# A change to a kernel

A Trainium2 kernel in raw Bass. Each change is traced through the code before it is run; then its result is given, and at the end why.

## The inputs

From the reference program:

~~~python
D_MODEL = 2048
BATCH = 1
SEQ = 512
DEPTH = 1
DEC_BATCH = 8
DEC_SEQ = 1
PAST_LEN = 4096
PAGE_SIZE = 128
A_HEADS = 8
A_KV_HEADS = 2
A_HEAD_DIM = 128
A_WIDTH = A_HEADS * A_HEAD_DIM
IDX_HEADS = 16
IDX_DIM = 64
TOPK_MAX = 256
Q_BLOCK = 128
B_HEADS = 8
B_KDIM = 128
B_VDIM = 128
B_WIDTH = B_HEADS * B_VDIM
CONV_W = 4
CONV_DIM = 2 * B_HEADS * B_KDIM + B_WIDTH
GDN_CHUNK = 64
NORM_EPS = 1e-6
_SPLIT_SIZES = (A_WIDTH, A_KV_HEADS * A_HEAD_DIM, A_KV_HEADS * A_HEAD_DIM, IDX_HEADS * IDX_DIM, IDX_DIM, IDX_HEADS, A_WIDTH,
                CONV_DIM, B_HEADS, B_HEADS, B_WIDTH, D_MODEL, D_MODEL)
N_IN = sum(_SPLIT_SIZES)
kernel_name = 'dsa_gdn_parallel_hybrid_step'
_drawn_inputs = setup_inputs
def setup_inputs(seed: int = 0) -> dict:
    key = jax.random.key(seed)
    ks = jax.random.split(key, 24)
    f32 = jnp.float32
    n_pages = PAST_LEN // PAGE_SIZE
    n_used = DEC_BATCH * n_pages
    n_pool = n_used + max(1, n_used // 4)
    def nrm(k, shape, s=1.0):
        return jax.random.normal(k, shape, f32) * s
    x_prompt = nrm(ks[0], (BATCH, SEQ, D_MODEL))
    x_sample = nrm(ks[1], (DEC_BATCH, DEC_SEQ, D_MODEL))
    cache_k = nrm(ks[2], (DEPTH, n_pool, PAGE_SIZE, A_KV_HEADS, A_HEAD_DIM))
    cache_v = nrm(ks[3], (DEPTH, n_pool, PAGE_SIZE, A_KV_HEADS, A_HEAD_DIM))
    cache_kidx = nrm(ks[4], (DEPTH, n_pool, PAGE_SIZE, IDX_DIM))
    state_conv = nrm(ks[5], (DEPTH, DEC_BATCH, CONV_W - 1, CONV_DIM))
    state_ssm = nrm(ks[6], (DEPTH, DEC_BATCH, B_HEADS, B_KDIM, B_VDIM), 0.05)
    page_table = jax.random.permutation(ks[7], n_pool)[:n_used].reshape(DEC_BATCH, n_pages).astype(jnp.int32)
    pre_norm = 1.0 + nrm(ks[8], (DEPTH, D_MODEL), 0.02)
    post_norm = 1.0 + nrm(ks[9], (DEPTH, D_MODEL), 0.02)
    w_in = nrm(ks[10], (DEPTH, D_MODEL, N_IN), D_MODEL ** -0.5)
    idx_k_norm = 1.0 + nrm(ks[11], (DEPTH, IDX_DIM), 0.02)
    conv_w = nrm(ks[12], (DEPTH, CONV_W, CONV_DIM), CONV_W ** -0.5)
    a_log = jnp.log(jax.random.uniform(ks[13], (DEPTH, B_HEADS), f32, 1.0, 16.0))
    dt = jnp.exp(jax.random.uniform(ks[14], (DEPTH, B_HEADS), f32, math.log(1e-3), math.log(1e-1)))
    dt_bias = dt + jnp.log(-jnp.expm1(-dt))
    gdn_norm = 1.0 + nrm(ks[15], (DEPTH, B_VDIM), 0.02)
    w_pa = nrm(ks[16], (DEPTH, A_WIDTH, D_MODEL), A_WIDTH ** -0.5)
    w_pb = nrm(ks[17], (DEPTH, B_WIDTH, D_MODEL), B_WIDTH ** -0.5)
    w_o = nrm(ks[18], (DEPTH, D_MODEL, D_MODEL), D_MODEL ** -0.5)
    return {'x_prompt': x_prompt, 'x_sample': x_sample, 'cache_k': cache_k, 'cache_v': cache_v,
            'cache_kidx': cache_kidx, 'state_conv': state_conv, 'state_ssm': state_ssm, 'page_table': page_table,
            'pre_norm': pre_norm, 'post_norm': post_norm, 'w_in': w_in, 'idx_k_norm': idx_k_norm, 'conv_w': conv_w,
            'a_log': a_log, 'dt_bias': dt_bias, 'gdn_norm': gdn_norm, 'w_pa': w_pa, 'w_pb': w_pb, 'w_o': w_o}
def setup_inputs(seed=0):
    import zlib
    import numpy as np
    out = dict(_drawn_inputs(seed))
    spreads = {}
    factors = {}
    for name, (base, spread) in spreads.items():
        noise = np.random.default_rng([zlib.crc32(name.encode()), seed]).standard_normal(out[name].shape)
        drawn = base * np.exp(spread * noise) if base else spread * noise
        out[name] = __import__('jax').numpy.asarray(drawn.astype(out[name].dtype))
    for name, factor in factors.items():
        out[name] = (out[name] * factor).astype(out[name].dtype)
    return out
~~~

## The kernel

This version passes the check below. Parts that the changes do not touch are left out, as marked.

~~~python
from contextlib import ExitStack
import concourse.bass as bass
from concourse import mybir
ALU = mybir.AluOpType
ACT = mybir.ActivationFunctionType
F32 = mybir.dt.float32
BF16 = mybir.dt.bfloat16
F16 = mybir.dt.float16
I32 = mybir.dt.int32
U32 = mybir.dt.uint32
AX = mybir.AxisListType.X
P = 128
D = 2048
KT = D // P
NP = 512
NS = 8
T = NP + NS
HALF = T // 2
TT = NP // P
TOK = [P] * TT + [NS]
HD = 128
# ... lines 22 to 24 left out
BH = 8
# ... lines 26 to 41 left out
C_GA = 7776
# ... lines 43 to 50 stand in the diff
def tok(t):
    return slice(t * P, t * P + TOK[t])
def build(nc, x_prompt, x_sample, cache_k, cache_v, cache_kidx, state_conv, state_ssm, page_table, pre_norm,
          post_norm, w_in, idx_k_norm, conv_w, a_log, dt_bias, gdn_norm, w_pa, w_pb, w_o,
          y_p, y_s, k_p, v_p, kidx_p, conv_p, ssm_p, k_s, v_s, kidx_s, conv_s, ssm_s):
    with ExitStack() as ctx:
        def sb(name, shape, dt=F32):
            return ctx.enter_context(nc.sbuf_tensor(name, shape, dt))
        def sem(name):
            return ctx.enter_context(nc.semaphore(name))
        hT = sb("hT", [P, KT, 2, T], F16)
        raw = sb("raw", [P, 2, KT, P])
        wsp = sb("wsp", [P, 2, 2, KT, P], F16)
        UA = sb("UA", [P, 20, T])
        UB = sb("UB", [P, 32, T])
# ... lines 66 to 68 left out
        idf = idx[:, :, :].rearrange("p a b -> p (a b)")
        hTf = hT[:, :, :, :].rearrange("p a s b -> p (a s b)").bitcast(F32)
        UA16 = UAf[:, 0:8 * T].bitcast(F16).rearrange("p (k s n) -> p k s n", k=8, s=2)
        UBq16 = UBf[:, U_BQ * T:(U_BQ + 8) * T].bitcast(F16).rearrange("p (k s n) -> p k s n", k=8, s=2)
        mT16 = UBf[:, 16 * T:32 * T].bitcast(F16).rearrange("p (k s n) -> p k s n", k=16, s=2)
        ident = sb("ident", [P, P])
        ones = sb("ones", [P, P])
# ... lines 76 to 79 left out
        stT = sb("stT", [P, 24, 24])
# ... lines 81 to 83 left out
        kIT = sb("kIT", [P, T])
# ... lines 85 to 99 left out
        qm = sb("qm", [P, 1088])
# ... lines 101 to 111 left out
        eps_c = small[:, 40:41]
# ... lines 113 to 119 left out
        def conv_col(j, tile):
            return parT[:, 16 + 24 * j + tile:17 + 24 * j + tile]
# ... lines 122 to 156 left out
        R2 = UAf[:, U_K * T:U_K * T + 4 * T]
        Mb = [R2[:, 512 * i:512 * i + 512].rearrange("p (c n) -> p c n", c=4) for i in range(4)]
        Yt = qm[:, 0:512].rearrange("p (c n) -> p c n", c=4)
        outn = qm[:, 512:1024].rearrange("p (c n) -> p c n", c=4)
        vnf = vn[:, :, :].rearrange("p a b -> p (a b)")
        Di = vnf[:, 0:512].rearrange("p (c n) -> p c n", c=4)
# ... lines 163 to 178 stand in the diff
        Yo = UAf[:, 0:5 * D].rearrange("p (t d) -> p t d", t=5)
# ... lines 180 to 183 left out
        pj = [ctx.enter_context(nc.psum_tensor(f"pj{i}", [P, 2, 512], F32)) for i in range(2)]
        mb = [ctx.enter_context(nc.psum_tensor(f"mb{i}", [P, 512], F32)) for i in range(4)]
        consts = sem("consts")
        par_in, st_in, wa_in = sem("par_in"), sem("st_in"), sem("wa_in")
# ... lines 188 to 198 stand in the diff
        idx_ps, idx_relu, idx_acc, idx_mask = sem("idx_ps"), sem("idx_relu"), sem("idx_acc"), sem("idx_mask")
        off_done, kraw_in = sem("off_done"), [sem("kraw_in0"), sem("kraw_in1")]
        kp_ps, kp_sb, ks_ps, ks_sum = sem("kp_ps"), sem("kp_sb"), sem("ks_ps"), sem("ks_sum")
        cnt_part, cnt_all, srch, topk = sem("cnt_part"), sem("cnt_all"), sem("srch"), sem("topk")
# ... lines 203 to 210 left out
        cv_ps, cv_sb, cv_out, cv_acc, cv_silu, cv_samp = (sem(n) for n in (
            "cv_ps", "cv_sb", "cv_out", "cv_acc", "cv_silu", "cv_samp"))
        nq_sq, nq_ps, nq_rt, nq_done = sem("nq_sq"), sem("nq_ps"), sem("nq_rt"), sem("nq_done")
# ... lines 214 to 216 left out
        g_sq, g_m, g_mt, g_yps = sem("g_sq"), sem("g_m"), sem("g_mt"), sem("g_yps")
        c_ks, c_r, c_vps, c_vn, c_st, c_s, c_o, g_oT, g_out, ssm_out = (sem(n) for n in (
            "c_ks", "c_r", "c_vps", "c_vn", "c_st", "c_s", "c_o", "g_oT", "g_out", "ssm_out"))
        S_in = [sem(f"S_in{i}") for i in range(4)]
        s_kq, s_bc, s_bcs, s_ks, s_vn, s_tps, s_tsb, s_vx, s_op, s_new = (sem(n) for n in (
# ... lines 222 to 227 stand in the diff
            "oT_ps", "oT_sb", "x_back", "y_fin", "y_out"))
        dve_c, act_c, pool_c = sem("dve_c"), sem("act_c"), sem("pool_c")
        def linker(eng, s):
            n = [0]
            def link(ins):
                n[0] += 1
                ins.then_inc(s, 1)
                eng.wait_ge(s, n[0])
            return link
        w_in_v = w_in[0].rearrange("(k p) n -> p k n", p=P)
        pa_v = w_pa[0].rearrange("(k p) n -> p k n", p=P)
        pb_v = w_pb[0].rearrange("(k p) n -> p k n", p=P)
# ... lines 240 to 246 left out
        def _(sp):
# ... lines 248 to 257 left out
            def load(slot, src, dst=None):
                sp.dma_start(raw[:, slot, :, :] if dst is None else dst, src).then_inc(w_in_s[slot], 16)
            def split_free(v):
                sp.wait_ge(w_lo, v)
                sp.sem_inc(waited, 1)
            def in_loads(i, base, col, first=0):
                for u in range(first, 4):
                    split_free(4 * i + (base + u - 1))
                    load(u % 2, w_in_v[:, :, bass.ds(col + P * u + 4 * P * i, P)])
# ... lines 267 to 269 left out
            with sp.Fori(1, 5) as i:
                in_loads(i, 0, C_Q)
            with sp.Fori(0, 8) as i:
                in_loads(i, L_C, C_ZA)
# ... lines 274 to 288 stand in the diff
                    load(u % 2, o_v[:, :, bass.ds(P * u + 4 * P * i, P)])
            sp.wait_ge(y_evac, 32)
            sp.wait_ge(proj_done, G_F)
# ... lines 292 to 397 left out
        def _(pe):
# ... lines 399 to 408 left out
            for t in range(5):
                n = TOK[t]
                pe.wait_ge(x_scaled, t + 1)
                for q in range(4):
                    e = 4 * t + q
                    if e >= 4:
                        pe.wait_ge(xT_sb, e - 3)
# ... lines 416 to 424 stand in the diff
                    for e, (xs, ws) in enumerate(((0, 0), (0, 1), (1, 0))):
                        m = te.matmul(mb[0][0:n, 96 * t:96 * t + 96], hT[:, k, xs, tok(t)], wa16[:, ws, k, :],
                                      start=(k == 0 and e == 0), stop=(k == KT - 1 and e == 2))
            m.then_inc(ab_ps, 1)
            pe.wait_ge(ki_done, 5)
            for t in range(5):
                n = TOK[t]
# ... lines 432 to 445 stand in the diff
                    if not (first and u < 2):
                        pe.wait_ge(proj_evac, 4 * i + (u - 1))
                    project(u % 2, u % 2, hT)
# ... lines 449 to 465 left out
            for n in range(48):
# ... lines 467 to 469 left out
                lo = 64 * (hh % 2)
# ... lines 471 to 590 left out
            for b in range(NS):
                m_ = NS + b
                pe.wait_ge(kv_in[m_ % 3], 32 * (m_ // 3 + 1))
                for n in range(AKV):
                    for half in range(2):
                        c = b * AH + n * GRP
                        m = te.matmul(mb[3][:, c:c + GRP], kv_sel[:, m_ % 3, half, n * HD:n * HD + HD],
# ... lines 598 to 621 stand in the diff
                head_sums(n)
            pe.wait_ge(nq_done, 16)
# ... lines 624 to 627 left out
            for h in range(BH):
# ... lines 629 to 632 left out
                for c in range(TT):
                    te.transpose(mb[0][:, c * P:c * P + P], UB[:, U_BK + h, tok(c)], ident[:, :])
                    te.transpose(mb[1][:, c * P:c * P + P], UB[:, U_BV + h, tok(c)], ident[:, :])
                    te.matmul(mb[3][:, c * P:c * P + P], UB[:, U_BK + h, tok(c)], UB[:, U_BK + h, tok(c)],
                              start=True, stop=True)
# ... lines 638 to 647 stand in the diff
                m.then_inc(g_tr, 1)
                pe.wait_ge(g_nt, 2 * h + 1)
                pe.wait_ge(g_y, 7 * h + 1)
                for s in range(1, 7):
                    M, MT = Mb[2 * ((s - 1) % 2)], Mb[2 * ((s - 1) % 2) + 1]
                    M2 = Mb[2 * (s % 2)]
# ... lines 654 to 670 stand in the diff
                    e = TT * h + c
# ... lines 672 to 679 stand in the diff
                    te.matmul(mb[2][:, c * P:c * P + P], kd[:, c, :], vnew, start=True, stop=True)
                    m = te.matmul(mb[3][:, c * P:c * P + P], atT[:, c, :], vnew, start=True, stop=True)
# ... lines 682 to 691 stand in the diff
            te.matmul(mb[0][:, 64:128], ones[0:NS, :], gsm[0:NS, 3, :], start=True, stop=True)
            te.matmul(mb[0][:, 128:192], ones[:, :], gsm[:, 4, :], start=True, stop=True).then_inc(s_bcs, 1)
# ... lines 694 to 711 left out
                head_sums(n)
# ... lines 713 to 736 stand in the diff
            pe.wait_ge(y_evac, 32)
            def out_T(i, j, first):
                pe.wait_ge(proj_evac, 4 * i + (93 + j))
# ... lines 740 to 760 left out
        def _(act):
# ... lines 762 to 776 left out
            def hi(slot, arrived, freed, i=None):
                act.wait_ge(w_in_s[slot], arrived)
                if freed is not None:
                    act.wait_ge(proj_done, freed)
                sc.activation(wsp[:, slot, 0, :, :].rearrange("p k n -> p (k n)"), raw[:, slot, :, :].rearrange("p k n -> p (k n)"),
                              ACT.Copy, scale=W_SC).then_inc(w_hi, 1)
            hi(0, 16, None)
# ... lines 784 to 790 stand in the diff
                act.wait_ge(x_tmp, e + 1)
                sc.activation(hT[:, 4 * q:4 * q + 4, 0, tok(t)], xtmp[:, e % 2, :, 0:n], ACT.Copy).then_inc(x_hi, 1)
# ... lines 793 to 797 left out
            def evac(dst, pair, done, func=ACT.Copy):
                act.wait_ge(proj_done, done)
                sc.activation(dst.rearrange("p (h n) -> p h n", h=2), pj[pair][:, :, 0:HALF], func, scale=UNSC).then_inc(proj_evac, 1)
            def evac_in(U, i, g0, u0):
                for u in range(4):
                    evac(U[:, bass.ds(4 * i + (u0 + u), 1), :].rearrange("p a b -> p (a b)"), u % 2, 4 * i + (g0 + u + 1))
                    hi(u % 2, 32 * i + 16 * ((g0 + u + 2) // 2 + 1), 4 * i + (g0 + u + 1))
# ... lines 805 to 867 left out
            sc.activation(Ls, Ls, ACT.Exp, bias=cols[0:64, 16:17], scale=A_SCALE, accum_out=cols[0:64, 17:18]).then_inc(s_exp, 1)
            act.wait_ge(sp_ps, 1)
# ... lines 870 to 902 stand in the diff
            link(sc.activation(alog, alog, ACT.Exp))
            sc.activation(gv[:, 2, :].rearrange("p (t h) -> p t h", t=5), ab[:, :, 88:96], ACT.Sigmoid).then_inc(dec_e, 1)
            act.wait_ge(dec_a, 2)
# ... lines 906 to 911 stand in the diff
                act.wait_ge(g_y, 7 * h + 1)
                sc.activation(Mb[1], mb[2][:, :].rearrange("p (c n) -> p c n", c=4), ACT.Copy).then_inc(g_nt, 1)
                act.wait_ge(g_tr, 2 * h + 2)
                sc.activation(atT, pj[0][:, 1, :].rearrange("p (c n) -> p c n", c=4), ACT.Copy).then_inc(g_nt, 1)
# ... lines 916 to 923 stand in the diff
                act.wait_ge(g_oT, h + 1)
# ... lines 925 to 930 stand in the diff
# ... lines 931 to 940 left out
            for q in range(16 + 2):
# ... lines 942 to 947 left out
                if q >= 2:
# ... lines 949 to 951 left out
# ... lines 952 to 984 stand in the diff
# ... lines 985 to 995 left out
        def _(dve):
# ... lines 997 to 1007 left out
            def lo(slot, n):
                dve.wait_ge(w_hi, n)
                ve.scalar_tensor_tensor(out=wsp[:, slot, 1, :, :].rearrange("p k n -> p (k n)"),
                                        in0=raw[:, slot, :, :].rearrange("p k n -> p (k n)"), scalar=W_SC,
                                        in1=wsp[:, slot, 0, :, :].rearrange("p k n -> p (k n)"),
                                        op0=ALU.mult, op1=ALU.subtract).then_inc(w_lo, 1)
# ... lines 1014 to 1023 left out
            dve.wait_ge(parT_sb, 3)
# ... lines 1025 to 1037 stand in the diff
                    ve.tensor_tensor(xtmp[:, e % 2, :, 0:n], mb[q][:, :].rearrange("p (a b) -> p a b", a=4)[:, :, 0:n],
                                     g_pre[:, 4 * q:4 * q + 4].unsqueeze(2).broadcast_to([P, 4, n]), ALU.mult).then_inc(x_tmp, 1)
                    if e:
                        x_lo(e - 1)
# ... lines 1042 to 1051 stand in the diff
            jk = junk[:, 0:5 * ID].rearrange("p (t d) -> p t d", t=5)
# ... lines 1053 to 1263 left out
            for n in range(AKV):
                ve.tensor_tensor(tS[:, :, n * GRP:n * GRP + GRP], tS[:, :, n * GRP:n * GRP + GRP],
                                 UA[:, U_V + n, NP:T].unsqueeze(2).broadcast_to([P, NS, GRP]), ALU.mult)
            link(ve.memset(cols[:, 60:62], 0.0))
# ... lines 1268 to 1298 stand in the diff
            link(ve.tensor_tensor(g3, ab[:, :, 80:88], dtb.unsqueeze(1).broadcast_to([P, 5, BH]), ALU.add))
# ... lines 1300 to 1317 left out
            c4 = "p (c n) -> p c n"
            for h in range(BH):
# ... lines 1320 to 1325 stand in the diff
                dve.wait_ge(g_msk, 2 * h + 1)
# ... lines 1327 to 1332 left out
                ve.tensor_tensor(outn, pj[0][:, 0, :].rearrange(c4, c=4), Di, ALU.mult).then_inc(g_at, 1)
                dve.wait_ge(g_tr, 2 * h + 1)
                ve.tensor_tensor(Yt, mb[2][:, :].rearrange(c4, c=4), ident[:, :].unsqueeze(1).broadcast_to([P, TT, P]),
# ... lines 1336 to 1342 stand in the diff
                for c in range(TT):
                    e = c * BH + h
# ... lines 1345 to 1347 left out
                    else:
# ... lines 1349 to 1354 stand in the diff
                            dve.wait_ge(ssm_out, 16 * h)
                        ve.tensor_copy(Sst, mb[2][:, 0:P]).then_inc(c_s, 1)
                        ve.tensor_copy(outn[:, 0, :], mb[3][:, 0:P]).then_inc(c_o, 1)
                    else:
# ... lines 1359 to 1361 left out
                        ve.scalar_tensor_tensor(out=outn[:, c, :], in0=pj[0][:, 0, c * P:c * P + P], scalar=ecum[:, e:e + 1],
# ... lines 1363 to 1368 stand in the diff
                                 gv[0:NS, src, 32:40].unsqueeze(2).broadcast_to([NS, BH, NS]), id8, ALU.mult)
            kS = UB[:, U_BK:U_BK + 8, NP:T]
# ... lines 1371 to 1400 left out
            for c in range(16):
                dve.wait_ge(z_silu, c + 1)
                dst = UA[:, c, :] if c < 8 else UB[:, U_BQ + c - 8, :]
# ... lines 1404 to 1407 left out
                ve.scalar_tensor_tensor(out=d16[:, 1, :], in0=gtmp, scalar=X_SC, in1=d16[:, 0, :],
                                        op0=ALU.mult, op1=ALU.subtract).then_inc(gated, 1)
                dve.wait_ge(gated, c + 1)
# ... lines 1411 to 1423 stand in the diff
                    dve.wait_ge(mrg, 12 * i + (3 * j + 2))
                    d16 = mT16[:, bass.ds(4 * i + j, 1), :, :]
                    ve.tensor_scalar(d16[:, :, 0, :].rearrange("p a b -> p (a b)"), m1, UNSC * X_SC, None, ALU.mult).then_inc(mrg, 1)
                    dve.wait_ge(mrg, 12 * i + (3 * j + 3))
                    ve.scalar_tensor_tensor(out=d16[:, :, 1, :].rearrange("p a b -> p (a b)"), in0=m1, scalar=UNSC * X_SC,
# ... lines 1429 to 1435 stand in the diff
                for u in range(4):
                    if not (last and u >= 2):
                        lo(u % 2, 4 * i + (L_F + u + 3))
                    dve.wait_ge(oT_ps, 4 * i + (u + 1))
                    col = P * u + 4 * P * i
# ... lines 1441 to 1476 left out
~~~

## The check

Each version is built for the chip and then run in the instruction-level simulator with its race detector on. The run must end, and the outputs must be finite and agree with the reference within bounds. A version can fail by a data race, a semaphore race, a deadlock, NaN or inf, wrong values, a read of memory that it has not written, or a refusal by the build. The simulator fills memory that was never written with NaN and refuses most reads of bytes that still belong to an earlier tile.

## Change 1, to the kernel above

~~~diff
--- before.py
+++ after.py
@@ -43,8 +43,8 @@
 C_GB = 9824
 U_K, U_V, U_QI = 8, 10, 12
 U_BQ, U_BK, U_BV = 8, 16, 24
-G_B, G_C, G_D, G_E, G_F = 0, 20, 52, 60, 124
-L_C, L_D, L_E, L_F = 20, 52, 60, 108
+G_B, G_C, G_D, G_G, G_E, G_F = 0, 20, 52, 60, 76, 124
+L_C, L_D, L_G, L_E, L_F = 20, 52, 60, 76, 108
 W_SC = 256.0
 X_SC = 16.0
 UNSC = 1.0 / (W_SC * X_SC)
@@ -163,16 +163,18 @@
         Sst = vnf[:, 512:640]
         rr = vnf[:, 640:768]
         vnew = vnf[:, 768:896]
-        nsq = idf[:, 0:T]
-        nrm = idf[:, T:2 * T]
-        cvt = idf[:, 2 * T:3 * T]
+        nsq = [idf[:, 0:T], idf[:, 2 * T:3 * T]]
+        nrm = [idf[:, T:2 * T], qm[:, 0:T]]
+        cvt = [idf[:, 2 * T:3 * T], idf[:, T:2 * T]]
+        gate = [kIT[:, :], stT[:, :, :].rearrange("p a b -> p (a b)")[:, 0:T]]
+        gate_d = nc.dram_tensor("gate_a", (KT, P, T), F32).ap()
         Sld = [idf[:, 512 * i:512 * i + 512].rearrange("p (r n) -> p r n", r=4) for i in range(4)]
         vexp = [R2[0:64, 512 * i:512 * i + 512].rearrange("p (r n) -> p r n", r=4) for i in range(2)]
         kns = gv[0:64, 8:12, :].rearrange("p a b -> p (a b)")[:, 0:P]
         kqs = gv[:, 1:5, :].rearrange("p a b -> p (a b)")[:, 0:P].rearrange("p (e t) -> p e t", t=2)
         gtmp = idf[:, 0:T]
         ga_sb = idf[:, 0:T]
-        gb_sb = idf[:, T:2 * T]
+        gb_sb = [idf[:, T:2 * T], qm[:, T:2 * T]]
         m1 = idf[:, 2 * T:3 * T]
         m2b = qm[:, 0:T]
         oT = [idf[:, 0:T], idf[:, T:2 * T]]
@@ -188,11 +190,11 @@
         x_in = [sem(f"x_in{t}") for t in range(5)]
         row_in = sem("row_in")
         w_in_s = [sem(f"w_slot{i}") for i in range(2)]
-        w_hi, w_lo, wa_hi, wa_lo, x_tmp, x_hi = sem("w_hi"), sem("w_lo"), sem("wa_hi"), sem("wa_lo"), sem("x_tmp"), sem("x_hi")
+        w_hi, w_lo, x_tmp, x_hi = sem("w_hi"), sem("w_lo"), sem("x_tmp"), sem("x_hi")
         parT_ps, parT_sb, sq_done, mean_sq, rms, x_scaled = (sem(n) for n in (
             "parT_ps", "parT_sb", "sq_done", "mean_sq", "rms", "x_scaled"))
-        xT_ps, xT_sb, ab_ps, ab_sb, ki_done, kiT_ps, kiT_sb = (sem(n) for n in (
-            "xT_ps", "xT_sb", "ab_ps", "ab_sb", "ki_done", "kiT_ps", "kiT_sb"))
+        xT_sb, ab_ps, ab_sb, ki_done, kiT_ps, kiT_sb = (sem(n) for n in (
+            "xT_sb", "ab_ps", "ab_sb", "ki_done", "kiT_ps", "kiT_sb"))
         proj_done, proj_evac, y_evac = sem("proj_done"), sem("proj_evac"), sem("y_evac")
         kv_ps, kv_sb, kv_out = sem("kv_ps"), sem("kv_sb"), sem("kv_out")
         q_swap, w_x, qw_done = sem("q_swap"), sem("w_x"), sem("qw_done")
@@ -222,6 +224,9 @@
             "s_kq", "s_bc", "s_bcs", "s_ks", "s_vn", "s_tps", "s_tsb", "s_vx", "s_op", "s_new"))
         S_out = [sem(f"S_out{i}") for i in range(4)]
         waited = sem("waited")
+        gate_out = [sem("gate_out0"), sem("gate_out1")]
+        gate_in = [sem("gate_in0"), sem("gate_in1")]
+        gate_sig = sem("gate_sig")
         mrg, g_nt_in = sem("mrg"), sem("g_nt_in")
         z_silu, gated = sem("z_silu"), sem("gated")
         oT_ps, oT_sb, x_back, y_fin, y_out = (sem(n) for n in (
@@ -274,15 +279,29 @@
             with sp.Fori(0, 2) as i:
                 in_loads(i, L_D, C_ZB)
             with sp.Fori(0, 4) as i:
-                for l in range(12):
-                    j, q = divmod(l, 3)
-                    split_free(12 * i + (L_E + l - 1))
+                in_loads(i, L_G, C_GA)
+            def gate_back(n, slot):
+                sp.dma_start(gate[slot].unsqueeze(1), gate_d[bass.ds(n, 1)].rearrange("n p t -> p n t")).then_inc(gate_in[slot], 16)
+            def merge_loads(i, first, last):
+                for j in range(4):
                     col = 4 * P * i + P * j
-                    if q < 2:
-                        load(l % 2, w_in_v[:, :, bass.ds(col + (C_GA, C_GB)[q], P)])
-                    else:
-                        load(l % 2, pa_v[:, :, bass.ds(col, P)], raw[:, l % 2, 0:8, :])
-                        load(l % 2, pb_v[:, :, bass.ds(col, P)], raw[:, l % 2, 8:16, :])
+                    split_free(8 * i + (L_E + 2 * j - 1))
+                    load(0, w_in_v[:, :, bass.ds(col + C_GB, P)])
+                    split_free(8 * i + (L_E + 2 * j))
+                    load(1, pa_v[:, :, bass.ds(col, P)], raw[:, 1, 0:8, :])
+                    load(1, pb_v[:, :, bass.ds(col, P)], raw[:, 1, 8:16, :])
+                    if first and j == 0:
+                        for r in range(2):
+                            sp.wait_ge(gate_out[r], 16 * 8)
+                        gate_back(0, 0)
+                    if not (last and j == 3):
+                        sp.wait_ge(gate_sig, 4 * i + (j + 1))
+                        sp.sem_inc(waited, 1)
+                        gate_back(4 * i + (j + 1), (j + 1) % 2)
+            merge_loads(0, True, False)
+            with sp.Fori(1, 3) as i:
+                merge_loads(i, False, False)
+            merge_loads(3, False, True)
             with sp.Fori(0, 4) as i:
                 for u in range(4):
                     split_free(4 * i + (L_F + u - 1))
@@ -416,9 +435,8 @@
                     for u in range(4):
                         k = 4 * q + u
                         m = te.transpose(mb[q][:, u * P:u * P + n], x_nat[0:n, t, k * P:k * P + P], ident[0:n, 0:n])
-                    m.then_inc(xT_ps, 1)
-            pe.wait_ge(xT_sb, 20)
-            pe.wait_ge(wa_lo, 1)
+                    m.then_inc(parT_ps, 1)
+            pe.wait_ge(xT_sb, 21)
             for t in range(5):
                 n = TOK[t]
                 for k in range(KT):
@@ -432,14 +450,26 @@
                 m = te.transpose(mb[1 + t // 4][:, (t % 4) * P:(t % 4) * P + n], kin[0:n, t, :, :].rearrange("p a b -> p (a b)"),
                                  ident[0:n, 0:n])
             m.then_inc(kiT_ps, 1)
+            def project_step(pair, slot, rhs, k, k0=0, kn=KT):
+                for ws, xs in ((0, 0), (0, 1), (1, 0)):
+                    for half in range(2):
+                        m = te.matmul(pj[pair][:, half, 0:HALF], wsp[:, slot, ws, k0 + k, :],
+                                      rhs[:, k, xs, half * HALF:half * HALF + HALF],
+                                      start=(k == 0 and ws + xs == 0), stop=(k == kn - 1 and ws == 1))
+                if k == kn - 1:
+                    m.then_inc(proj_done, 1)
             def project(pair, slot, rhs, k0=0, kn=KT):
                 for k in range(kn):
-                    for ws, xs in ((0, 0), (0, 1), (1, 0)):
-                        for half in range(2):
-                            m = te.matmul(pj[pair][:, half, 0:HALF], wsp[:, slot, ws, k0 + k, :],
-                                          rhs[:, k, xs, half * HALF:half * HALF + HALF],
-                                          start=(k == 0 and ws + xs == 0), stop=(k == kn - 1 and ws == 1))
-                m.then_inc(proj_done, 1)
+                    project_step(pair, slot, rhs, k, k0, kn)
+            gate_step = [0]
+            def gate_part(n):
+                for x in range(n):
+                    f, k = divmod(gate_step[0], KT)
+                    gate_step[0] += 1
+                    if k == 0:
+                        pe.wait_ge(w_lo, L_G + f + 1)
+                        pe.wait_ge(proj_evac, G_G + f)
+                    project_step(1, f % 2, hT, k)
             def tiles_b(i, first):
                 for u in range(4):
                     pe.wait_ge(w_lo, 4 * i + (u + 1))
@@ -598,24 +628,24 @@
                                       PTs_s[:, half, c:c + GRP], start=(half == 0), stop=(half == 1))
                 m.then_inc(so_ps, 1)
             pe.wait_ge(so_sb, 1)
-            with pe.Fori(0, 2) as i:
-                for u in range(4):
-                    pe.wait_ge(w_lo, 4 * i + (L_D + u + 1))
-                    pe.wait_ge(proj_evac, 4 * i + (G_D + u - 1))
-                    project(u % 2, u % 2, hT)
-            pe.wait_ge(proj_evac, G_E)
             for q in range(6):
                 if q >= 2:
                     pe.wait_ge(cv_sb, q - 1)
                 for u in range(4):
                     m = te.transpose(mb[q % 2][0:11, u * P:u * P + P], UB[:, U_BQ + 4 * q + u, NP - 3:T], ident[:, :])
                 m.then_inc(cv_ps, 1)
+            with pe.Fori(0, 2) as i:
+                for u in range(4):
+                    pe.wait_ge(w_lo, 4 * i + (L_D + u + 1))
+                    pe.wait_ge(proj_evac, 4 * i + (G_D + u - 1))
+                    project(u % 2, u % 2, hT)
+            pe.wait_ge(proj_evac, G_G)
             def head_sums(n):
                 pe.wait_ge(nq_sq, n + 1)
-                if n >= 1:
-                    pe.wait_ge(nq_rt, n)
+                if n >= 2:
+                    pe.wait_ge(nq_rt, n - 1)
                 for half in range(2):
-                    m = te.matmul(pj[0][:, half, 0:HALF], ones[:, :], nsq[:, half * HALF:half * HALF + HALF],
+                    m = te.matmul(pj[n % 2][:, half, 0:HALF], ones[:, :], nsq[n % 2][:, half * HALF:half * HALF + HALF],
                                   start=True, stop=True)
                 m.then_inc(nq_ps, 1)
             for n in range(16):
@@ -638,10 +668,12 @@
                     m = te.matmul(pj[0][:, 0, c * P:c * P + P], UB[:, U_BQ + h, tok(c)], UB[:, U_BK + h, tok(c)],
                                   start=True, stop=True)
                 m.then_inc(g_pre_ps, 1)
+                gate_part(5)
                 pe.wait_ge(g_n, h + 1)
                 for c in range(TT):
                     m = te.transpose(mb[2][:, c * P:c * P + P], Mb[0][:, c, :], ident[:, :])
                 m.then_inc(g_tr, 1)
+                gate_part(1)
                 pe.wait_ge(g_at, h + 1)
                 for c in range(TT):
                     m = te.transpose(pj[0][:, 1, c * P:c * P + P], outn[:, c, :], ident[:, :])
@@ -654,17 +686,19 @@
                     if s > 1:
                         pe.wait_ge(g_mt, 5 * h + s - 1)
                     for c in range(TT):
-                        m = te.matmul(pj[1][:, 0, c * P:c * P + P], MT[:, c, :], M[:, c, :], start=True, stop=True)
+                        m = te.matmul(mb[0][:, c * P:c * P + P], MT[:, c, :], M[:, c, :], start=True, stop=True)
                     m.then_inc(g_sq, 1)
                     if s < 6:
                         for c in range(TT):
-                            m = te.matmul(pj[1][:, 1, c * P:c * P + P], M[:, c, :], MT[:, c, :], start=True, stop=True)
+                            m = te.matmul(mb[1][:, c * P:c * P + P], M[:, c, :], MT[:, c, :], start=True, stop=True)
                         m.then_inc(g_sq, 1)
+                    gate_part(1)
                     pe.wait_ge(g_m, 6 * h + s)
                     pe.wait_ge(g_y, 7 * h + s)
                     for c in range(TT):
                         m = te.matmul(mb[3][:, c * P:c * P + P], M2[:, c, :], Yt[:, c, :], start=True, stop=True)
                     m.then_inc(g_yps, 1)
+                    gate_part(1)
                 pe.wait_ge(g_nt, 2 * h + 2)
                 pe.wait_ge(g_y, 7 * h + 7)
                 for c in range(TT):
@@ -672,8 +706,10 @@
                     if c:
                         pe.wait_ge(c_s, e)
                         te.matmul(mb[0][:, c * P:c * P + P], UB[:, U_BK + h, tok(c)], Sst, start=True, stop=True).then_inc(c_ks, 1)
+                    gate_part(1)
                     pe.wait_ge(c_r, e + 1)
                     te.matmul(mb[1][:, c * P:c * P + P], Yt[:, c, :], rr, start=True, stop=True).then_inc(c_vps, 1)
+                    gate_part(1)
                     pe.wait_ge(c_vn, e + 1)
                     if e:
                         pe.wait_ge(c_o, e)
@@ -682,10 +718,12 @@
                     if c:
                         m = te.matmul(pj[0][:, 0, c * P:c * P + P], UB[:, U_BQ + h, tok(c)], Sst, start=True, stop=True)
                     m.then_inc(c_st, 1)
+                    gate_part(1)
                 pe.wait_ge(c_o, TT * h + TT)
                 for c in range(TT):
                     m = te.transpose(mb[2][:, c * P:c * P + P], outn[:, c, :], ident[:, :])
                 m.then_inc(g_oT, 1)
+                gate_part(2)
                 pe.wait_ge(g_out, h + 1)
             pe.wait_ge(s_bc, 1)
             te.matmul(mb[0][:, 0:64], ones[0:NS, :], gsm[0:NS, 2, :], start=True, stop=True)
@@ -713,24 +751,17 @@
             pe.wait_ge(gated, 16)
             def merge(i, first):
                 for j in range(4):
-                    def arrived(l):
-                        pe.wait_ge(w_lo, 12 * i + (L_E + l + 1))
-                    l = 3 * j
-                    arrived(l)
-                    if first and j == 0:
-                        pass
-                    else:
+                    before = not (first and j == 0)
+                    pe.wait_ge(w_lo, 8 * i + (L_E + 2 * j + 1))
+                    if before:
                         pe.wait_ge(y_evac, 8 * i + (2 * j - 1))
-                    project(0, l % 2, hT)
-                    arrived(l + 1)
-                    if not (first and j == 0):
+                    project(j % 2, 0, hT)
+                    pe.wait_ge(w_lo, 8 * i + (L_E + 2 * j + 2))
+                    if before:
                         pe.wait_ge(y_evac, 8 * i + 2 * j)
-                    project(1, (l + 1) % 2, hT)
-                    arrived(l + 2)
-                    pe.wait_ge(proj_evac, 8 * i + (G_E + 2 * j + 1))
-                    project(0, l % 2, UA16, 0, 8)
-                    pe.wait_ge(proj_evac, 8 * i + (G_E + 2 * j + 2))
-                    project(1, l % 2, UBq16, 8, 8)
+                    project(1 - j % 2, 1, UA16, 0, 8)
+                    pe.wait_ge(proj_evac, 4 * i + (G_E + j + 1))
+                    project(j % 2, 1, UBq16, 8, 8)
             merge(0, True)
             with pe.Fori(1, 4) as i:
                 merge(i, False)
@@ -784,7 +815,7 @@
             hi(1, 16, None)
             act.wait_ge(wa_in, 32)
             sc.activation(wa16[:, 0, :, :].rearrange("p k n -> p (k n)"), wa.rearrange("p k n -> p (k n)"), ACT.Copy,
-                          scale=W_SC).then_inc(wa_hi, 1)
+                          scale=W_SC).then_inc(x_hi, 1)
             for e in range(20):
                 t, q = divmod(e, 4)
                 n = TOK[t]
@@ -870,33 +901,39 @@
             link(sc.activation(tmpS, mb[2][:, 128:192], ACT.Copy))
             sc.activation(PTs_s.rearrange("p h c -> p (h c)"), mb[2][:, 0:128], ACT.Copy).then_inc(sp_sb, 1)
             act.wait_ge(so_sb, 1)
-            with act.Fori(0, 2) as i:
-                evac_in(UA, i, G_D, U_QI)
             for q in range(6):
                 act.wait_ge(cv_ps, q + 1)
-                if q:
-                    act.wait_ge(cv_out, 16 + 32 * q)
-                sc.activation(R2[0:11, 0:512], mb[q % 2][0:11, :], ACT.Copy).then_inc(cv_sb, 1)
+                if q == 4:
+                    act.wait_ge(cv_out, 16 + 32 * 4)
+                win = R2[0:11, 512 * (q % 4):512 * (q % 4) + 512]
+                sc.activation(win, mb[q % 2][0:11, :], ACT.Copy).then_inc(cv_sb, 1)
                 act.wait_ge(cv_sb, q + 1)
-                act.dma_start(conv_p[0, 0, :, 512 * q:512 * q + 512], R2[0:3, 0:512]).then_inc(cv_out, 16)
-                act.dma_start(conv_s[0, :, 2, 512 * q:512 * q + 512], R2[3:11, 0:512]).then_inc(cv_out, 16)
+                act.dma_start(conv_p[0, 0, :, 512 * q:512 * q + 512], win[0:3, :]).then_inc(cv_out, 16)
+                act.dma_start(conv_s[0, :, 2, 512 * q:512 * q + 512], win[3:11, :]).then_inc(cv_out, 16)
+            for g_ in range(8):
+                evac(UA[:, U_QI + g_, :], g_ % 2, G_D + g_ + 1)
+                hi(g_ % 2, 16 * ((L_D + g_ + 2) // 2 + 1), G_D + g_ + 1)
+                for c in range(3 * g_, 3 * g_ + 3):
+                    act.wait_ge(cv_acc, c + 1)
+                    sc.activation(UB[:, U_BQ + c, :], cvt[c % 2], ACT.Silu).then_inc(cv_silu, 1)
+            act.wait_ge(cv_silu, 24)
             act.wait_ge(cv_out, 16 + 32 * 6)
-            act.wait_ge(kv_out, 32 * 5 + 16 * 5)
-            for c in range(24):
-                act.wait_ge(cv_acc, c + 1)
-                sc.activation(UB[:, U_BQ + c, :], cvt, ACT.Silu).then_inc(cv_silu, 1)
-            def norm_steps(n):
-                src = UB[:, U_BQ + n, :] if n < 16 else UB[:, U_BQ + n - 16, :]
-                if n:
-                    act.wait_ge(nq_ps, n)
-                sc.activation(nsq, src, ACT.Square).then_inc(nq_sq, 1)
-                act.wait_ge(nq_ps, n + 1)
-                if n:
-                    act.wait_ge(nq_done, n)
-                sc.activation(nrm.rearrange("p (h n) -> p h n", h=2), pj[0][:, :, 0:HALF], ACT.Sqrt, bias=eps_c,
-                              scale=1.0 if n < 16 else 1.0 / HD).then_inc(nq_rt, 1)
-            for n in range(16):
-                norm_steps(n)
+            def norms(n0, n1):
+                for n in range(n0, n1 + 1):
+                    if n < n1:
+                        src = UB[:, U_BQ + n, :] if n < 16 else UB[:, U_BQ + n - 16, :]
+                        if n >= 2:
+                            act.wait_ge(nq_ps, n - 1)
+                        sc.activation(nsq[n % 2], src, ACT.Square).then_inc(nq_sq, 1)
+                    m = n - 1
+                    if m >= n0:
+                        act.wait_ge(nq_ps, m + 1)
+                        if m >= 2:
+                            act.wait_ge(nq_done, m - 1)
+                        link(sc.activation(nrm[m % 2].rearrange("p (h n) -> p h n", h=2), pj[m % 2][:, :, 0:HALF], ACT.Ln, bias=eps_c,
+                                           scale=1.0 if m < 16 else 1.0 / HD))
+                        sc.activation(nrm[m % 2], nrm[m % 2], ACT.Exp, scale=-0.5).then_inc(nq_rt, 1)
+            norms(0, 16)
             act.wait_ge(dec_a, 1)
             link(sc.activation(gv[:, 1, :], gv[:, 1, :], ACT.Exp, scale=-1.0))
             link(sc.activation(gv[:, 1, :], gv[:, 1, :], ACT.Ln, bias=1.0))
@@ -906,6 +943,13 @@
             link(sc.activation(gv[:, 4, 0:32], gv[:, 3, 0:32], ACT.Exp))
             link(sc.activation(gv[:, 5, 0:32], gv[:, 5, 0:32], ACT.Exp))
             sc.activation(gv[:, 6, 0:32], gv[:, 6, 0:32], ACT.Exp).then_inc(dec_e, 1)
+            def gate_out_tile(f):
+                if f >= 2:
+                    act.wait_ge(gate_out[f % 2], 16 * (f // 2))
+                evac(gate[f % 2], 1, G_G + f + 1)
+                hi(f % 2, 16 * ((L_G + f + 2) // 2 + 1) + (16 if f == 15 else 0), G_G + f + 1)
+                act.wait_ge(proj_evac, G_G + f + 1)
+                act.dma_start(gate_d[f], gate[f % 2]).then_inc(gate_out[f % 2], 16)
             for h in range(BH):
                 act.wait_ge(g_nt_in, h + 1)
                 sc.activation(Di, Di, ACT.Exp, scale=-1.0).then_inc(g_exp, 1)
@@ -916,8 +960,9 @@
                 for s in range(1, 6):
                     act.wait_ge(g_sq, 11 * h + 2 * s)
                     act.wait_ge(g_m, 6 * h + s)
-                    sc.activation(Mb[2 * (s % 2) + 1], pj[1][:, 1, :].rearrange("p (c n) -> p c n", c=4),
+                    sc.activation(Mb[2 * (s % 2) + 1], mb[1][:, :].rearrange("p (c n) -> p c n", c=4),
                                   ACT.Copy).then_inc(g_mt, 1)
+                gate_out_tile(2 * h)
                 for c in range(TT):
                     act.wait_ge(c_vps, TT * h + c + 1)
                     sc.activation(vnew, mb[1][:, c * P:c * P + P], ACT.Copy).then_inc(c_vn, 1)
@@ -925,6 +970,7 @@
                 sc.activation(UB[:, U_BQ + h, 0:NP], mb[2][:, :], ACT.Copy).then_inc(g_out, 1)
                 act.wait_ge(c_s, TT * h + TT)
                 act.dma_start(ssm_p[0, 0, h], Sst).then_inc(ssm_out, 16)
+                gate_out_tile(2 * h + 1)
             act.wait_ge(ssm_out, 16 * BH)
             def load_S(q, n):
                 h, b0 = q // 2, 4 * (q % 2)
@@ -952,33 +998,32 @@
                     act.dma_start(ssm_s[0, b0:b0 + 4, h].rearrange("b k v -> k b v"), Sld[m % 4]).then_inc(S_out[m % 4], 16)
             for r in range(4):
                 act.wait_ge(S_out[r], 16 * 4)
-            for n in range(16, 24):
-                norm_steps(n)
+            norms(16, 24)
             for c in range(16):
                 z = UB[:, c, :] if c < 8 else UA[:, U_QI + c - 8, :]
                 sc.activation(z, z, ACT.Silu).then_inc(z_silu, 1)
             act.wait_ge(gated, 16)
-            def hi_in_merge(i, l, freed):
-                n = 0
-                for x in range(l % 2, min(l, 11) + 1, 2):
-                    n += 32 if x % 3 == 2 else 16
-                if l > 11:
-                    n += 16
-                hi(l % 2, 128 * i + (480 + n), freed)
-            with act.Fori(0, 4) as i:
+            act.sem_inc(gate_sig, 1)
+            W0 = 16 * (L_E // 2)
+            def merge(i, last):
                 for j in range(4):
-                    evac(ga_sb, 0, 16 * i + (G_E + 4 * j + 1), ACT.Sigmoid)
-                    hi_in_merge(i, 3 * j + 2, 16 * i + (G_E + 4 * j + 1))
-                    evac(gb_sb, 1, 16 * i + (G_E + 4 * j + 2), ACT.Sigmoid)
-                    hi_in_merge(i, 3 * j + 3, 16 * i + (G_E + 4 * j + 2))
-                    hi_in_merge(i, 3 * j + 4, 16 * i + (G_E + 4 * j + 4))
+                    e_ = last and j == 3
+                    evac(gb_sb[j % 2], j % 2, 12 * i + (G_E + 3 * j + 1), ACT.Sigmoid)
+                    hi(0, 64 * i + (W0 + 16 * (j + 2)), 12 * i + (G_E + 3 * j + 1))
+                    act.wait_ge(gate_in[j % 2], 32 * i + 16 * (j // 2 + 1))
+                    sc.activation(ga_sb, gate[j % 2], ACT.Sigmoid).then_inc(gate_sig, 1)
+                    hi(1, 128 * i + (W0 + 32 * (j + 2) - (16 if e_ else 0)), 12 * i + (G_E + 3 * j + 3))
+            with act.Fori(0, 3) as i:
+                merge(i, False)
+            merge(3, True)
+            W_F = [W0 + 16 * 16, W0 + 32 * 16]
             def outs(i, first, last):
                 for u in range(4):
                     if not (first and u < 2):
                         act.wait_ge(oT_ps, 4 * i + (u - 1))
                     evac(oT[u % 2], u % 2, 4 * i + (G_F + u + 1))
                     if not (last and u >= 2):
-                        hi(u % 2, 32 * i + (992 + 16 * ((u + 2) // 2 + 1)), 4 * i + (G_F + u + 1))
+                        hi(u % 2, 32 * i + (W_F[u % 2] + 16 * ((u + 2) // 2 + 1)), 4 * i + (G_F + u + 1))
             outs(0, True, False)
             with act.Fori(1, 3) as i:
                 outs(i, False, False)
@@ -1025,13 +1070,13 @@
             def x_lo(e):
                 t, q = divmod(e, 4)
                 n = TOK[t]
-                dve.wait_ge(x_hi, e + 1)
+                dve.wait_ge(x_hi, e + 2)
                 ve.tensor_tensor(hT[:, 4 * q:4 * q + 4, 1, tok(t)], xtmp[:, e % 2, :, 0:n], hT[:, 4 * q:4 * q + 4, 0, tok(t)],
                                  ALU.subtract).then_inc(xT_sb, 1)
             for t in range(5):
                 n = TOK[t]
                 for q in range(4):
-                    dve.wait_ge(xT_ps, 4 * t + q + 1)
+                    dve.wait_ge(parT_ps, 4 * t + q + 3)
                     e = 4 * t + q
                     if e >= 2:
                         dve.wait_ge(xT_sb, e - 1)
@@ -1042,10 +1087,10 @@
             x_lo(19)
             lo(0, 1)
             lo(1, 2)
-            dve.wait_ge(wa_hi, 1)
+            dve.wait_ge(x_hi, 1)
             ve.scalar_tensor_tensor(out=wa16[:, 1, :, :].rearrange("p k n -> p (k n)"), in0=wa.rearrange("p k n -> p (k n)"),
                                     scalar=W_SC, in1=wa16[:, 0, :, :].rearrange("p k n -> p (k n)"),
-                                    op0=ALU.mult, op1=ALU.subtract).then_inc(wa_lo, 1)
+                                    op0=ALU.mult, op1=ALU.subtract).then_inc(xT_sb, 1)
             dve.wait_ge(ab_ps, 1)
             ve.tensor_scalar(ab[:, 0:4, :].rearrange("p a b -> p (a b)"), mb[0][:, 0:384], UNSC, None, ALU.mult)
             link(ve.tensor_scalar(ab[0:NS, 4, :], mb[0][0:NS, 384:480], UNSC, None, ALU.mult))
@@ -1268,31 +1313,29 @@
             dve.wait_ge(so_ps, NS)
             ve.tensor_tensor(UA[:, 0:8, NP:T].rearrange("p h b -> p b h"), mb[3][:, 0:64].rearrange("p (b h) -> p b h", b=NS),
                              tS, ALU.add).then_inc(so_sb, 1)
-            with dve.Fori(0, 2) as i:
-                for u in range(4):
-                    lo(u % 2, 4 * i + (L_D + u + 3))
             dve.wait_ge(cv_ps, 6)
             for c in range(24):
-                chan = UB[:, U_BQ + c, :]
-                if c:
-                    dve.wait_ge(cv_silu, c)
-                link(ve.tensor_scalar(cvt, chan, conv_col(3, c), None, ALU.mult))
+                chan, cv = UB[:, U_BQ + c, :], cvt[c % 2]
+                if c >= 2:
+                    dve.wait_ge(cv_silu, c - 1)
+                link(ve.tensor_scalar(cv, chan, conv_col(3, c), None, ALU.mult))
                 for j in range(3):
                     d = 3 - j
-                    ve.scalar_tensor_tensor(out=cvt[:, d:NP], in0=chan[:, 0:NP - d], scalar=conv_col(j, c), in1=cvt[:, d:NP],
+                    ve.scalar_tensor_tensor(out=cv[:, d:NP], in0=chan[:, 0:NP - d], scalar=conv_col(j, c), in1=cv[:, d:NP],
                                             op0=ALU.mult, op1=ALU.add).then_inc(cv_samp, 1)
-                    m = ve.scalar_tensor_tensor(out=cvt[:, NP:T], in0=stT[:, c, j::3], scalar=conv_col(j, c), in1=cvt[:, NP:T],
+                    m = ve.scalar_tensor_tensor(out=cv[:, NP:T], in0=stT[:, c, j::3], scalar=conv_col(j, c), in1=cv[:, NP:T],
                                                 op0=ALU.mult, op1=ALU.add)
                     if j < 2:
                         link(m)
                         dve.wait_ge(cv_samp, 3 * c + j + 1)
                 m.then_inc(cv_acc, 1)
+                if c % 3 == 2:
+                    lo(c // 3 % 2, L_D + c // 3 + 3)
             def norm_mul(n):
                 dve.wait_ge(nq_rt, n + 1)
-                link(ve.reciprocal(nrm, nrm))
                 dst = UB[:, U_BQ + n, :] if n < 16 else UB[:, U_BQ + n - 16, :]
                 sc_ = A_SCALE if n < 8 else (1.0 if n < 16 else gdn_g)
-                ve.scalar_tensor_tensor(out=dst, in0=dst, scalar=sc_, in1=nrm, op0=ALU.mult, op1=ALU.mult).then_inc(nq_done, 1)
+                ve.scalar_tensor_tensor(out=dst, in0=dst, scalar=sc_, in1=nrm[n % 2], op0=ALU.mult, op1=ALU.mult).then_inc(nq_done, 1)
             for n in range(16):
                 norm_mul(n)
             g3 = gv[:, 3, :].rearrange("p (t h) -> p t h", t=5)
@@ -1320,6 +1363,8 @@
                 dve.wait_ge(g_row, h + 1)
                 link(ve.tensor_tensor(Di, mb[2][:, :].rearrange(c4, c=4), hc(cum, h), ALU.subtract))
                 ve.tensor_scalar(Di, Di, 0.0, None, ALU.max).then_inc(g_nt_in, 1)
+                if h:
+                    lo(1, L_G + 2 * h + 2)
                 dve.wait_ge(g_pre_ps, h + 1)
                 ve.tensor_tensor(kd, mb[0][:, :].rearrange(c4, c=4), hc(kdec, h), ALU.mult)
                 ve.tensor_tensor(vb, mb[1][:, :].rearrange(c4, c=4), hc(beta, h), ALU.mult)
@@ -1336,7 +1381,7 @@
                                  ALU.add).then_inc(g_y, 1)
                 for s in range(1, 7):
                     dve.wait_ge(g_sq, 11 * h + 2 * s - 1)
-                    ve.tensor_copy(Mb[2 * (s % 2)], pj[1][:, 0, :].rearrange(c4, c=4)).then_inc(g_m, 1)
+                    ve.tensor_copy(Mb[2 * (s % 2)], mb[0][:, :].rearrange(c4, c=4)).then_inc(g_m, 1)
                     dve.wait_ge(g_yps, 6 * h + s)
                     dve.wait_ge(g_y, 7 * h + s)
                     ve.tensor_tensor(Yt, Yt, mb[3][:, :].rearrange(c4, c=4), ALU.add).then_inc(g_y, 1)
@@ -1349,6 +1394,8 @@
                         dve.wait_ge(c_ks, 3 * h + c)
                         ve.scalar_tensor_tensor(out=rr, in0=mb[0][:, c * P:c * P + P], scalar=nbe[:, e:e + 1], in1=vb[:, c, :],
                                                 op0=ALU.mult, op1=ALU.add).then_inc(c_r, 1)
+                    if c == 2:
+                        lo(0, L_G + 2 * h + 3)
                     dve.wait_ge(c_st, n + 1)
                     if c == 0:
                         if h:
@@ -1363,6 +1410,7 @@
                                                 in1=outn[:, c, :], op0=ALU.mult, op1=ALU.add).then_inc(c_o, 1)
                     dve.wait_ge(c_s, n + 1)
             dve.wait_ge(g_out, BH)
+            lo(1, L_G + 2 * BH + 2)
             id8 = ident[0:NS, 0:NS].unsqueeze(1).broadcast_to([NS, BH, NS])
             for src, slot in ((0, 2), (2, 3)):
                 ve.tensor_tensor(gsm[0:NS, slot, :].rearrange("p (h b) -> p h b", h=BH),
@@ -1411,13 +1459,12 @@
             h2 = "p (h n) -> p h n"
             def merge(i):
                 for j in range(4):
-                    n = 4 * i + j
-                    lo(j % 2, 12 * i + (L_E + 3 * j + 3))
-                    lo((j + 1) % 2, 12 * i + (L_E + 3 * j + 4))
-                    dve.wait_ge(proj_done, 16 * i + (G_E + 4 * j + 3))
-                    ve.tensor_tensor(m1.rearrange(h2, h=2), pj[0][:, :, 0:HALF], ga_sb.rearrange(h2, h=2), ALU.mult).then_inc(y_evac, 1)
-                    dve.wait_ge(proj_done, 16 * i + (G_E + 4 * j + 4))
-                    ve.tensor_tensor(m2b.rearrange(h2, h=2), pj[1][:, :, 0:HALF], gb_sb.rearrange(h2, h=2), ALU.mult).then_inc(mrg, 1)
+                    lo(0, 8 * i + (L_E + 2 * j + 3))
+                    dve.wait_ge(proj_done, 12 * i + (G_E + 3 * j + 2))
+                    dve.wait_ge(gate_sig, 4 * i + (j + 2))
+                    ve.tensor_tensor(m1.rearrange(h2, h=2), pj[1 - j % 2][:, :, 0:HALF], ga_sb.rearrange(h2, h=2), ALU.mult).then_inc(y_evac, 1)
+                    dve.wait_ge(proj_done, 12 * i + (G_E + 3 * j + 3))
+                    ve.tensor_tensor(m2b.rearrange(h2, h=2), pj[j % 2][:, :, 0:HALF], gb_sb[j % 2].rearrange(h2, h=2), ALU.mult).then_inc(mrg, 1)
                     dve.wait_ge(y_evac, 8 * i + (2 * j + 1))
                     dve.wait_ge(mrg, 12 * i + (3 * j + 1))
                     ve.tensor_tensor(m1, m1, m2b, ALU.add).then_inc(mrg, 1)
@@ -1429,7 +1476,7 @@
                                             in1=d16[:, :, 0, :].rearrange("p a b -> p (a b)"),
                                             op0=ALU.mult, op1=ALU.subtract).then_inc(y_evac, 1)
                     dve.wait_ge(y_evac, 8 * i + (2 * j + 2))
-                    lo(j % 2, 12 * i + (L_E + 3 * j + 5))
+                    lo(1, 8 * i + (L_E + 2 * j + 4))
             with dve.Fori(0, 4) as i:
                 merge(i)
             def back(i, last):
~~~

### Trace

1. Hunks in diff order.
 - Constants: adds a G_G/L_G phase at 60; G_E and L_E become 76.
 - Views: two buffers each for `nsq`, `nrm`, `cvt`, `gb_sb`; `gate` on `kIT` and `stT`; DRAM `gate_d`.
 - Semaphores: drops `wa_hi`, `wa_lo`, `xT_ps`; adds `gate_out`, `gate_in` (two each) and `gate_sig`.
 - SP: sixteen C_GA loads, then `merge_loads` with `gate_back`.
 - PE: `parT_ps` and `xT_sb` take over; `project_step`/`gate_part`; conv transposes move before phase D; `head_sums` alternates `pj`; squares go to `mb[0]`/`mb[1]`; three projections per merge step.
 - ACT: `x_hi` takes wa; conv windows; D evacuations among the Silus; `norms` by Ln/Exp; `gate_out_tile`; new merge.
 - DVE: matching waits and `lo` calls.

2. Startup. ACT's wa write makes `x_hi` 1, so tile e gives e+2, matching `dve.wait_ge(x_hi, e + 2)`. DVE makes 20 `x_lo` increments plus one for wa; PE waits 21. `parT_ps, 4*t+q+3` needs exactly two earlier increments; those lines are left out, so this stays undecided.

3. Conv transposes moved up. Are `mb[0]`, `mb[1]` free? PE has passed `so_sb`, after DVE's earlier work. ACT windows: q=0..3 use columns 0..2047 of R2 (2080 wide). q=4 waits 16+128, every DMA issued so far; `cv_out` 16+192 comes before the norms, hence before Mb is written. The removed `kv_out` wait guards a source not shown.

4. Phase D with conv. ACT trip g evacuates, does `hi` giving w_hi 55+g, then three Silus. DVE does three convs, then `lo(.., 55+g)`. PE trip 2 needs w_lo 55 and evac 53, both from trip 0. Last g=7: `lo` reaches 62 = L_G+2. cvt at c=2 waits `cv_silu` 1, the reader of cvt[0]. No cycle.

5. Norms. nsq[n%2] at n=2 waits `nq_ps` 1. pj[n%2] at n=2 waits `nq_rt` 1, whose Exp follows the linked Ln that read pj. nrm at m=2 waits `nq_done` 1. nrm[0] shares bytes with cvt[1], and nsq[1] with cvt[0]: ACT waits `cv_silu` 24 first. nrm[1] in qm covers Yt and eight columns of outn; PE waits `nq_done` 16 before the heads. In the second run ACT has passed `g_oT` 8, and all `S_out` waits release Sld. Exp(-0.5·Ln(x+eps)) is the reciprocal root, so dropping `reciprocal` is consistent.

6. Gate step count per head: 5+1, six trips of 2, four of 3, and 2, so 6+12+12+2 = 32, two tiles. Eight heads make 16 tiles. Tile 2h ends after s=5's second part; s=6's first part starts 2h+1, needing evac G_G+2h+1. ACT runs `gate_out_tile(2h)` right after its s=5 copy, whose inputs PE has already produced. Could its `hi` block first? The evac precedes `hi`, so PE is released.

7. Weights through the heads. Head 0 uses w_lo 61, 62. At c==2 `lo(0, 63)` needs w_hi 63 from gate_out_tile(0), issued before ACT's c loop. Head 1's `lo(1, 64)` needs gate_out_tile(1), whose proj_done comes from PE's final `gate_part(2)`, before `g_out`. Head 7: `lo(0, 77)`, then `lo(1, 78)` after the loop; merge continues at 79. ACT f=15 waits 16·39+16 = 640: slot 1 had 38 loads (608) plus pa and pb (32). f=14 waits 624 = 39·16. Both exact.

8. PSUM in the heads. Squares overwrite mb[0]/mb[1] after DVE's kd/vb reads, since PE waits `g_y` 7h+1. At s, `g_m` 6h+s-1 was waited and `g_mt` 5h+s-1 is waited; after s=6 both banks are free for c. pj[1] is left to the gate group. Its two halves are separate banks, so `start` clears nothing else, agreeing with the Trainium skill's PSUM page, which confines a clear to the bank written.

9. Gate storage. stT flattens to 576, and 520 are used; its conv readers ended by `cv_acc` 24. `gate_out[f%2]` is waited before each rewrite; ACT waits proj_evac before the DMA. SP waits 128 on both before reading back, eight DMAs each. The Trainium skill's DMA page says only the full count means landed; one transfer per slot is in flight.

10. Merge, SP against ACT. `gate_sig` is 1 after `gated`, then n+2 after sigmoid n. gate_back(n) waits n, so sigmoid n-2 is finished. Does SP stall ACT's `hi(0)`? Load 2j+2 lies behind `gate_sig` ≥ 4i+j+1, which sigmoid j-1 gave. For j=0 it is the `sem_inc`, and tiles 76 and 77 were loaded before. No cycle.

11. Merge counts. W0=608. Slot 0 next: 608+16(4i+j+2). Slot 1 next: 608+32(4i+j+2); last minus 16 = 608+512+16. W_F follows. proj_done ends at 76+48 = 124 = G_F; proj_evac ends at 92, fitting the old `93 + j`. w_lo ends at 110 = L_F+2.

12. Merge buffers. PE's first project into pj[j%2] waits y_evac 2j-1, the m1 read of the same pair. The second waits 2j, past the m2b read; the third waits the gb evac. ga_sb is single: sigmoid j follows proj_done 3j+1, which follows y_evac 2j-1, the reader of ga_sb j-1. gb_sb[1] = qm[520:1040] is clear of m2b and inside 1088.

13. Weighing. No printed line yields a fault. Open are the `parT_ps` base and `kv_out`. The riskiest new access is ACT's sigmoid into the single `ga_sb`, closed by `pe.wait_ge(y_evac, 8 * i + (2 * j - 1))` ahead of the gb projection. The forecast is a pass.

Verdict before the run: it passes the check (chance of passing: 80 in 100).

### Result

The version passed the check.

## Why change 1 passed

A near version deadlocked:

~~~text
DeadlockException: Deadlock detected!
simulate(): machine quiescent with 17 timeline(s) still parked — deadlock:
  core 0 I-11611: parked on SemWait { wait: SyncWait { sync_type: semaphore, id: 110, ant_name: Some("w_slot0"), wait_mode: sem_ge_imm, wait_value: Some(624), wait_reg: None }, receive_overhead_ns: 4 }
  core 0 I-1204: parked on SemWait { wait: SyncWait { sync_type: semaphore, id: 229, ant_name: Some("s_tsb"), wait_mode: sem_ge_imm, wait_value: Some(2), wait_reg: None }, receive_overhead_ns: 35 }
[cut]
~~~

From that version to this one:

~~~diff
--- before.py
+++ after.py
@@ -283,5 +283,5 @@
             def gate_back(n, slot):
                 sp.dma_start(gate[slot].unsqueeze(1), gate_d[bass.ds(n, 1)].rearrange("n p t -> p n t")).then_inc(gate_in[slot], 16)
-            def merge_loads(i, last):
+            def merge_loads(i, first, last):
                 for j in range(4):
                     col = 4 * P * i + P * j
@@ -291,14 +291,16 @@
                     load(1, pa_v[:, :, bass.ds(col, P)], raw[:, 1, 0:8, :])
                     load(1, pb_v[:, :, bass.ds(col, P)], raw[:, 1, 8:16, :])
+                    if first and j == 0:
+                        for r in range(2):
+                            sp.wait_ge(gate_out[r], 16 * 8)
+                        gate_back(0, 0)
                     if not (last and j == 3):
                         sp.wait_ge(gate_sig, 4 * i + (j + 1))
                         sp.sem_inc(waited, 1)
                         gate_back(4 * i + (j + 1), (j + 1) % 2)
-            for r in range(2):
-                sp.wait_ge(gate_out[r], 16 * 8)
-            gate_back(0, 0)
-            with sp.Fori(0, 3) as i:
-                merge_loads(i, False)
-            merge_loads(3, True)
+            merge_loads(0, True, False)
+            with sp.Fori(1, 3) as i:
+                merge_loads(i, False, False)
+            merge_loads(3, False, True)
             with sp.Fori(0, 4) as i:
                 for u in range(4):
~~~

The tightest place is the end of the gate phase. In `gate_out_tile(f)`, `hi(f % 2, ...)` runs before `act.dma_start(gate_d[f], gate[f % 2])`. For f=14 that `hi` waits for `w_in_s[0]` at 16·39 = 624. Slot 0 takes even tiles, so the 39th load is tile 76, the first `load(0, w_in_v[:, :, bass.ds(col + C_GB, P)])` of `merge_loads`. For f=15 it waits for slot 1 at 640, which the first `pa_v` and `pb_v` loads complete.

The near version put `sp.wait_ge(gate_out[r], 16 * 8)` ahead of all merge loads. SP then waited for the stores of tiles 14 and 15, while ACT sat in tile 14's `hi` waiting for load 76. The message shows that wait: I-11611 on `w_slot0` at 624. I-1204 on `s_tsb` is likely downstream.

Here `if first and j == 0:` puts the wait and `gate_back(0, 0)` after the three loads. Those loads need only `w_lo` 75 and 76: `lo(0, L_G + 2 * h + 3)` at h=6 and `lo(1, L_G + 2 * h + 2)` at h=7. The latter needs `w_hi` 76, given by tile 13. The cycle is open. The rule comes from the code: each queue stalls at its own wait, so what the wait needs must not lie behind it.

On a chip. No chip run of this version is shown, and a pass in the simulator leaves that open.

The trace in hindsight. The forecast was right. Step 7 recounted the two tightest values, 624 and 640, correctly, and step 10 noted that "tiles 76 and 77 were loaded before". Step 9 quoted the wait on 128 without asking what ACT must pass before the stores of tiles 14 and 15, so the cycle was never named. Step 13 picked `ga_sb` as the riskiest access instead. The `parT_ps` base in step 2, the dropped `kv_out` wait in step 3 and the earlier readers of `kIT`, which step 9 does not mention, rest on left-out lines; the pass settles these in the simulator only.

To carry over. When a load queue gains a wait for stores issued by another engine, check whether that engine must first pass a wait on a load that sits behind the new wait. Do this for the last tiles, where prefetch reaches into the next phase.
